# A change to a kernel

A Trainium2 kernel in Tile. Each change is traced through the code before it is run; then its result is given, and at the end why.

## The inputs

From the reference program:

~~~python
D_MODEL = 1024
BATCH = 1
SEQ = 1024
DEPTH = 1
GRID_W = 64
CTX_LEN = 256
MLA_HEADS = 8
QK_NOPE = 128
QK_ROPE = 64
V_DIM = 128
Q_LORA = 384
KV_LORA = 256
ROPE_BASE = 10000.0
ROPE_PAIRS = QK_ROPE // 4
Q_BLOCK = 128
ATTN_SCALE = (QK_NOPE + QK_ROPE) ** -0.5
MLA_WIDTH = MLA_HEADS * V_DIM
ML_HEADS = 4
ML_INNER = 1024
ML_HEAD_DIM = ML_INNER // ML_HEADS
QKV_BLOCK = 4
QKV_NBLK = ML_INNER // QKV_BLOCK
CONV_W = 5
CHUNK = 128
N_EXPERTS = 16
EXPERT_FF = 1024
CAP_FACTOR = 2
EPS = 1e-6
IN_SIZES = (Q_LORA, KV_LORA, QK_ROPE, ML_INNER, ML_INNER, D_MODEL, D_MODEL)
IN_DIM = Q_LORA + KV_LORA + QK_ROPE + 2 * ML_INNER + 2 * D_MODEL
kernel_name = "hybrid_mla_mlstm_ec_moe_dit"
~~~

The reference program's inputs, by name, type and shape:

~~~text
x: float32 [1, 1024, 1024]
c: float32 [1, 1024]
ctx: float32 [1, 256, 1024]
c_ctx: float32 [1024]
w_mod: float32 [1, 1024, 6144]
b_mod: float32 [1, 6144]
norm1: float32 [1, 1024]
w_in: float32 [1, 1024, 4800]
q_norm: float32 [1, 384]
w_uq: float32 [1, 384, 1536]
kv_norm: float32 [1, 256]
w_ukv: float32 [1, 256, 2048]
conv_w: float32 [1, 5, 1024]
conv_b: float32 [1, 1024]
w_qblk: float32 [1, 256, 4, 4]
w_kblk: float32 [1, 256, 4, 4]
w_vblk: float32 [1, 256, 4, 4]
w_gate: float32 [1, 3072, 16]
b_gate: float32 [1, 16]
ml_norm: float32 [1, 1024]
ml_skip: float32 [1, 1024]
w_out: float32 [1, 1024, 1024]
norm2: float32 [1, 1024]
w_router: float32 [1, 1024, 16]
w_e_gate: float32 [1, 16, 1024, 1024]
w_e_up: float32 [1, 16, 1024, 1024]
w_e_down: float32 [1, 16, 1024, 1024]
final_norm: float32 [1024]
~~~

## The kernel

This version passes the check below. Parts that the changes do not touch are left out, as marked.

~~~python
from contextlib import ExitStack
import numpy as np
import concourse.bass as bass
import concourse.tile as tile
from concourse import mybir
import concourse._compat as _compat
def _quiet(msg, *args, **kwargs):
    kwargs.pop("level", None)
_compat.warn_once_per_call_stack = _quiet
_compat.log.warn_once_per_call_stack = _quiet
try:
    bass.log.warn_once_per_call_stack = _quiet
# ... lines 13 to 21 left out
PSUM = bass.MemoryType.PSUM
DRAM = bass.MemoryType.DRAM
P = 128
D = 1024
T = 1024
TC = 256
TA = T + TC
# ... lines 29 to 31 left out
NE = 16
SCALE = (128 + 64) ** -0.5
SEGS = [(0, 512), (512, 512), (1024, 256)]
# ... lines 35 to 44 left out
U_, WK_, KEEP_, FL_, WI_ = 3, 8, 9, 10, 11
N_EARLY, N_LATE, N_HI = 5, 6, 4
N_RAW = N_EARLY + N_LATE
def rows_bcast(ap, n, offset=0):
    return bass.AP(tensor=ap.tensor, offset=ap.offset + offset, ap=[[0, P], [1, n]])
def body(tc, A, out, dbg=None, upto=99):
    nc = tc.nc
    dbg = dbg or {}
    V, S, G, TE = nc.vector, nc.scalar, nc.gpsimd, nc.tensor
    def dump(name, src, dst=None):
        if name in dbg:
            nc.sync.dma_start(dbg[name] if dst is None else dst(dbg[name]), src)
    def mm(o, l, r, start, stop):
        TE.matmul(o, l, r, start=start, stop=stop, skip_group_check=True)
    def split(hi, lo, raw):
        S.copy(hi, raw)
        V.tensor_sub(lo, raw, hi)
    es = ExitStack()
    cp = es.enter_context(tc.tile_pool(name="consts", bufs=1))
    dr = es.enter_context(tc.tile_pool(name="dram", bufs=1, space=DRAM))
# ... lines 65 to 67 left out
    kpe_d = dr.tile([2, P, TA], F32, name="kpe_d")
# ... lines 69 to 81 left out
    ones = cp.tile([P, P], F32, name="ones")
    V.memset(ones, 1.0)
    sq_q = cp.tile([P, 8], F32, name="sq_q")
# ... lines 85 to 88 left out
    def rstd_from(pool, dst, ss, n, tags=None):
# ... lines 90 to 93 left out
        V.tensor_scalar(v, ss, 1.0 / n, EPS, op0=ALU.mult, op1=ALU.add)
# ... lines 95 to 97 left out
        V.scalar_tensor_tensor(v, v, -0.5, t, op0=ALU.mult, op1=ALU.mult)
        V.scalar_tensor_tensor(dst, v, 1.5, t, op0=ALU.add, op1=ALU.mult)
    def rstd_dve(pool, dst, ss, n):
        w = dst.shape[1]
        v = pool.tile([P, w], F32, name=f"rv{w}", bufs=2)
        t = pool.tile([P, w], F32, name=f"rt{w}", bufs=2)
        y = pool.tile([P, w], F32, name=f"ry{w}", bufs=2)
        V.tensor_scalar(v, ss, 1.0 / n, EPS, op0=ALU.mult, op1=ALU.add)
        V.tensor_scalar(y.bitcast(I32), v.bitcast(I32), -0.5, float(0x5f3759df), op0=ALU.mult, op1=ALU.add)
        for k in range(3):
            V.tensor_mul(t, v, y)
            V.scalar_tensor_tensor(t, t, -0.5, y, op0=ALU.mult, op1=ALU.mult)
            V.scalar_tensor_tensor(dst if k == 2 else y, t, 1.5, y, op0=ALU.add, op1=ALU.mult)
# ... lines 111 to 120 left out
    hT = [[hpool.tile([P, 8, n], F32R, name=f"hT{s}_{i}") for i, (o, n) in enumerate(SEGS)] for s in range(2)]
    pw_ = tc.tile_pool(name="pw", bufs=1, reuse_waits="tile")
    pw = pw_.__enter__()
    psm_ = tc.tile_pool(name="psm", bufs=1, space=PSUM, reuse_waits="tile")
    psm = psm_.__enter__()
    whi, wlo = {}, {}
    def load_w(b):
        w = pw.tile([P, 8, P], F32, name="wraw", bufs=2)
        nc.sync.dma_start(w, A["win"][b])
        hi = pw.tile([P, 8, P], F32R, name="whi", bufs=2)
        lo = pw.tile([P, 8, P], F32R, name="wlo", bufs=2)
        split(hi, lo, w)
        whi[b], wlo[b] = hi, lo
    def proj(b, si):
        o, n = SEGS[si]
        ps = psm.tile([P, 512], F32, name="mm", bufs=4)
        for k in range(8):
            mm(ps[:, :n], whi[b][:, k, :], hT[0][si][:, k, :], k == 0, False)
            mm(ps[:, :n], whi[b][:, k, :], hT[1][si][:, k, :], False, False)
            mm(ps[:, :n], wlo[b][:, k, :], hT[0][si][:, k, :], False, k == 7)
        return ps[:, :n]
    with tc.tile_pool(name="p0", bufs=1) as p0, tc.tile_pool(name="ps0", bufs=1, space=PSUM) as ps0:
# ... lines 143 to 150 left out
        def turn_x(si, d, dst):
            for c, dg in enumerate(diag[si]):
                mm(dst[:, c * P:(c + 1) * P], xs[SEGS[si][0] // P + c][:, d * P:(d + 1) * P], dg, True, True)
        diag = {}
        def norms(si):
            o, n = SEGS[si]
            tiles = range(o // P, (o + n) // P)
            ss = p0.tile([P, len(tiles)], F32, name=f"ss{len(tiles)}", bufs=2)
            for c, i in enumerate(tiles):
                jk = p0.tile([P, D], BF16, name="jkx", bufs=1)
                S.activation(jk, xs[i], AF.Square, accum_out=ss[:, c:c + 1])
            rstd_dve(p0, ss, ss, D)
            diag[si] = []
            for c, i in enumerate(tiles):
                dg = p0.tile([P, P], F32, name="dg", bufs=5)
                V.tensor_scalar(dg, ident, ss[:, c:c + 1], None, op0=ALU.mult)
                diag[si].append(dg)
        for i in range(4):
            load_x(i)
        for c in range(2):
            for q in range(2):
# ... lines 172 to 174 left out
                S.copy(sbc[c][:, q * 512:(q + 1) * 512], tp)
        norms(0)
        for d in range(8):
            tp = ps0.tile([P, 512], F32, name="tp", bufs=2)
            turn_x(0, d, tp)
            S.copy(xT[:, d, :], tp)
        mps = [ps0.tile([2, 512], F32, name="mps", bufs=2) for n in range(2)]
        for k in range(8):
            wt = p0.tile([P, D], F32, name="wm", bufs=4)
            nc.sync.dma_start(wt, A["wmod_s"][k * P:(k + 1) * P])
            for c in range(2):
                jk = p0.tile([P, D], BF16, name="jk", bufs=1)
                V.scalar_tensor_tensor(jk, wt, 1.0, sbc[c], op0=ALU.mult, op1=ALU.mult, accum_out=b1[:, k, c:c + 1])
# ... lines 188 to 191 left out
        with tc.issue_after(last.ins):
            load_w(0)
            load_x(4)
            load_x(5)
        for n in range(2):
            S.copy(mrow[:, n * 512:(n + 1) * 512], mps[n])
# ... lines 198 to 200 left out
        V.tensor_tensor(a1, mt, col("bmod", 8, 8)[:, :, None].to_broadcast([P, 8, 2]), op=ALU.add)
        V.scalar_tensor_tensor(a1, a1, 1.0, col("norm1", 0, 8)[:, :, None].to_broadcast([P, 8, 2]),
                               op0=ALU.add, op1=ALU.mult)
        V.tensor_tensor(b1, b1, col("bmod", 0, 8)[:, :, None].to_broadcast([P, 8, 2]), op=ALU.add)
        def hidden(si, d, src):
            n, kind = SEGS[si][1], 0 if si < 2 else 1
# ... lines 207 to 218 left out
        load_w(1)
        load_x(8)
        load_x(9)
        for si in (1, 2):
            norms(si)
            for d in range(8):
                tp = ps0.tile([P, 512], F32, name="tp", bufs=2)
                turn_x(si, d, tp)
                hidden(si, d, tp[:, :SEGS[si][1]])
    if "hT" in dbg:
        for si, (o, n) in enumerate(SEGS):
            for s in range(2):
                nc.sync.dma_start(dbg["hT"][s][:, :, o:o + n], hT[s][si].bitcast(F32))
    xca = xcpool.tile([P, 8, T], F32, name="xca")
    xc = [xca[:, b, :] for b in range(8)]
    with ExitStack() as s1:
        ps1 = s1.enter_context(tc.tile_pool(name="ps1", bufs=1, space=PSUM, reuse_waits="tile"))
        pa_ = tc.tile_pool(name="pa", bufs=1, reuse_waits="tile")
        p1 = pa_.__enter__()
# ... lines 238 to 246 left out
        for b in range(8):
            bt = p1.tile([P, 3, P], F32, name="bt", bufs=2)
            nc.sync.dma_start(bt, A["bdT"][b])
            wps = ps1.tile([P, 512], F32, name="tr", bufs=4)
# ... lines 251 to 256 left out
        for b in range(8):
            if b > 0:
                load_w(b)
# ... lines 260 to 263 left out
            for si, (o, n) in enumerate(SEGS):
                ps = proj(b, si)
                S.copy(xm[:, off[si]:off[si] + n], ps)
            cv = p1.tile([P, TA + 4], F32, name="cv", bufs=2)
            cw = lambda w: col("convw", b * 5 + w)
            V.tensor_scalar(cv, xm[:, 0:TA + 4], cw(0), col("convb", b), op0=ALU.mult, op1=ALU.add)
            for w in range(1, 5):
                V.scalar_tensor_tensor(cv, xm[:, w:w + TA + 4], cw(w), cv, op0=ALU.mult, op1=ALU.add)
# ... lines 272 to 274 left out
            for x in range(2):
                vk = p1.tile([P, 10, P], F32, name=f"vk{x}", bufs=2)
                for q in range(0, 10, 3):
                    m = min(3, 10 - q)
                    tr = ps1.tile([P, 3, 144], F32, name="tr", bufs=4)
# ... lines 280 to 291 left out
        gate_prep(tc, A, pg, ps1, gacc, gat, rows_d, ident, ones)
# ... lines 293 to 295 left out
        p1 = pa_.__enter__()
        sb = p1.tile([P, D], F32, name="sb")
        for k in range(0, 8, 4):
            tr = ps1.tile([P, 512], F32, name="tr", bufs=4)
            for c in range(4):
                TE.transpose(tr[:, c * P:(c + 1) * P], sil[:, k + c, 0:1].to_broadcast([P, P]), ident)
            S.copy(sb[:, k * P:(k + 4) * P], tr)
        for j in range(8):
            sz = p1.tile([P, T], F32, name="sz", bufs=2)
            for w in (2, 0, 1):
                b = 14 + 8 * w + j
                load_w(b)
                if w < 2:
                    sg = p1.tile([P, T], F32, name="sg", bufs=2)
                for si in range(2):
                    o, n = SEGS[si]
                    ps = proj(b, si)
                    if w == 2:
                        S.activation(sz[:, o:o + n], ps, AF.Sigmoid)
                    else:
                        S.activation(sg[:, o:o + n], ps, AF.Sigmoid)
                        if w == 0:
                            V.tensor_mul(sg[:, o:o + n], sg[:, o:o + n], sz[:, o:o + n])
                if w == 0:
                    nc.sync.dma_start(g2_d[j], sg)
                if w == 1:
                    nc.sync.dma_start(g1_d[j], sg)
            for jj in range(4 * j, 4 * j + 4):
                wt = p1.tile([P, D], F32, name="wt", bufs=2)
                nc.sync.dma_start(wt, A["wmod_b"][jj * P:(jj + 1) * P])
                jk = p1.tile([P, D], F32, name="jk", bufs=1)
                V.scalar_tensor_tensor(jk, wt, 1.0, sb, op0=ALU.mult, op1=ALU.mult, accum_out=bcols[:, jj:jj + 1])
        V.tensor_add(bcols, bcols, col("bmod", 16, 32))
        V.tensor_scalar(bcols[:, 16:24], bcols[:, 16:24], 1.0, None, op0=ALU.add)
        V.tensor_mul(bcols[:, 16:24], bcols[:, 16:24], col("norm2", 0, 8))
        pa_.__exit__(None, None, None)
        pa_ = tc.tile_pool(name="pb", bufs=1, reuse_waits="tile")
        p1 = pa_.__enter__()
        qlp = tc.tile_pool(name="qlat", bufs=1, side="right", reuse_waits="tile")
        qlpool = qlp.__enter__()
        qh = qlpool.tile([P, 3, T], F32R, name="qh")
        ql = qlpool.tile([P, 3, T], F32R, name="ql")
        wqp = tc.tile_pool(name="wq", bufs=1, side="right", reuse_waits="tile")
        wq = wqp.__enter__()
        wqr = [wq.tile([P, 2, 3, P], F32, name="wqr")]
# ... lines 341 to 351 stand in the diff
            for si in range(2):
                o, n = SEGS[si]
                ps = proj(8 + j, si)
                if j == 0:
                    S.activation(sums[si], ps, AF.Square)
                else:
                    sq = p1.tile([P, 512], F32, name="lsq", bufs=1)
                    S.activation(sq, ps, AF.Square)
                    V.tensor_add(sums[si], sums[si], sq)
                t = p1.tile([P, 512], F32, name="kt", bufs=2)
                S.activation(t, ps, AF.Copy, scale=col("qnorm", j))
# ... lines 363 to 394 stand in the diff
        def kv_out(si, kr, sq):
            o, n = SEGS[si]
            m = n // P
            kss = ps1.tile([P, 512], F32, name="tr", bufs=4)
            for i in range(m):
                mm(kss[:, i:i + 1], sq[:, i * P:(i + 1) * P], ones[:, 0:1], True, True)
            rs = p1.tile([P, m], F32, name=f"kvrs{m}", bufs=1)
            rstd_dve(p1, rs, kss[:, :m], 256)
            rb = ps1.tile([P, 512], F32, name="tr", bufs=4)
            for i in range(m):
                mm(rb[:, i * P:(i + 1) * P], rs[:, i:i + 1].to_broadcast([P, P]), ident, True, True)
            for j in range(2):
                V.tensor_mul(kr[:, j, :n], kr[:, j, :n], rb[:, :n])
                hi = p1.tile([P, 512], F32R, name="lhi", bufs=2)
                lo = p1.tile([P, 512], F32R, name="llo", bufs=2)
                split(hi[:, :n], lo[:, :n], kr[:, j, :n])
# ... lines 411 to 419 stand in the diff
                    sq = p1.tile([P, 512], F32, name="sqs", bufs=2)
                    S.activation(sq[:, :n], ps, AF.Square)
                else:
                    sq1 = p1.tile([P, 512], F32, name="lsq", bufs=1)
                    S.activation(sq1[:, :n], ps, AF.Square)
# ... lines 425 to 431 stand in the diff
    hp.__exit__(None, None, None)
    p4a_ = tc.tile_pool(name="p4a", bufs=1, reuse_waits="tile")
    ml = Mlstm(tc, A, p4a_.__enter__(), xc, gat, vk_d, g2_d, rows_d, ident, col, rstd_dve)
    with tc.tile_pool(name="pq", bufs=1, reuse_waits="tile") as p1, \
            tc.tile_pool(name="psq", bufs=1, space=PSUM, reuse_waits="tile") as ps1:
        wqr.append(p1.tile([P, 6, 3, P], F32, name="wqr"))
        nc.sync.dma_start(wqr[1], A["wuq_n"][:, 2:8])
        ropeq = p1.tile([P, 8, 2, 64], F32, name="ropeq")
        def cut(h):
            hi = wq.tile([P, 3, P], F32R, name="wqh", bufs=2)
            lo = wq.tile([P, 3, P], F32R, name="wql", bufs=2)
            split(hi, lo, wqr[0][:, h] if h < 2 else wqr[1][:, h - 2])
            return hi, lo
        def queries(h):
            hi, lo = parts.pop(h)
            if h + 1 < HEADS:
                parts[h + 1] = cut(h + 1)
            for si in range(2):
                o, n = SEGS[si]
                ps = ps1.tile([P, 512], F32, name="mm", bufs=5)
                for k in range(3):
                    mm(ps, hi[:, k, :], qh[:, k, o:o + n], k == 0, False)
                    mm(ps, hi[:, k, :], ql[:, k, o:o + n], False, False)
                    mm(ps, lo[:, k, :], qh[:, k, o:o + n], False, k == 2)
                rh = p1.tile([P, 512], F32R, name="rh", bufs=4)
                rl = p1.tile([P, 512], F32R, name="rl", bufs=4)
                split(rh, rl, ps)
                nc.gpsimd.dma_start(qn_d[h, 0][:, o:o + n], rh.bitcast(F32))
                stored = nc.gpsimd.dma_start(qn_d[h, 1][:, o:o + n], rl.bitcast(F32))
            return stored
        def turned(i):
            ps = ps1.tile([P, 512], F32, name="mm", bufs=5)
# ... lines 464 to 468 left out
            t = p1.tile([P, 512], F32, name="kt", bufs=2)
            t2 = p1.tile([P, 512], F32, name="kt2", bufs=2)
# ... lines 471 to 473 left out
            for x in range(4):
                s0, s1 = 16 * x, 16 * (x ^ 1)
                V.tensor_mul(t2.rearrange("p (h f) -> p h f", f=64)[:, :, s0:s0 + 16], ph[:, :, s1:s1 + 16],
                             ropeq[:, i, 1:2, s0:s0 + 16].to_broadcast([P, 8, 16]))
            V.tensor_add(t, t, t2)
            hl = p1.tile([P, 8, 2, 64], F32R, name="qhl", bufs=2)
            tv = t.rearrange("p (h f) -> p h f", f=64)
            S.copy(hl[:, :, 0, :], tv)
            done = V.tensor_sub(hl[:, :, 1, :], tv, hl[:, :, 0, :])
            return hl, done
        def rest(i, hl):
            c = slice(i * P, (i + 1) * P)
            qp = p1.tile([P, 8, P], F32R, name="qp", bufs=2)
            for g in range(2):
                tr = ps1.tile([P, 512], F32, name="tr", bufs=3)
                for x in range(4):
                    TE.transpose(tr[:, x * P:(x + 1) * P],
                                 hl[:, 4 * g + x].rearrange("p a f -> p (a f)").bitcast(F32), ident)
                S.copy(qp[:, 4 * g:4 * g + 4, :], tr.rearrange("p (h n) -> p h n", n=P))
            return nc.gpsimd.dma_start(qp_d[:, :, c].rearrange("h p n -> p h n"), qp.bitcast(F32))
        parts = {0: cut(0)}
        nc.sync.dma_start(ropeq, A["rope_q"])
        before = None
        for h in range(HEADS):
            stored = queries(h)
            if h == 0:
                wph = p1.tile([P, 3, 512], F32R, name="wph")
                wpl = p1.tile([P, 3, 512], F32R, name="wpl")
                split(wph, wpl, wpr)
            with tc.issue_after(stored.ins):
                if h in (0, 3):
                    ml.context(h // 3, nc.gpsimd)
                if h in (1, 4):
                    ml.rows(h // 3, nc.gpsimd)
            if h > 0:
                hl, _ = turned(h - 1)
                if before is not None:
                    rest(h - 2, before)
# ... lines 512 to 522 stand in the diff
        ml.latent(0, nc.gpsimd)
        ml.latent(1, nc.gpsimd)
    wqp.__exit__(None, None, None)
    qlp.__exit__(None, None, None)
    dump("bcols", bcols)
    dump("sq_q", sq_q)
    if "xc" in dbg:
        for b in range(8):
            nc.sync.dma_start(dbg["xc"][b][:, :T], xc[b])
    dump("gat", gat)
    if "lat" in dbg:
        with tc.tile_pool(name="dbg", bufs=1) as dp:
            for nm, t in (("qn", qn_d.rearrange("h s p n -> (h s) p n")), ("qp", qp_d), ("kvlat", kvlat_d.rearrange("s p a b -> s p (a b)")), ("kp", kpe_d), ("g2", g2_d), ("g1", g1_d)):
                for j in range(t.shape[0]):
                    x = dp.tile([P, t.shape[2]], F32, name="dbg" + nm)
                    nc.sync.dma_start(x, t[j])
                    nc.sync.dma_start(dbg[nm][j], x)
    kvp = tc.tile_pool(name="kvp", bufs=1, side="right", reuse_waits="tile")
    kvpool = kvp.__enter__()
    with ExitStack() as s4:
        p4 = s4.enter_context(tc.tile_pool(name="p4", bufs=1, reuse_waits="tile"))
        ps4 = s4.enter_context(tc.tile_pool(name="ps4", bufs=1, space=PSUM, reuse_waits="tile"))
        ml.start(p4, ps4, (0, 1))
        ml.context(2)
        ml.context(3)
        ml.walk((0, 1))
        ml.rows(2)
        ml.rows(3)
        ml.masks(2)
        ml.masks(3)
        ml.latent(2)
        ml.latent(3)
        ml.begin((2, 3))
        ml.start(p4, ps4, (2, 3))
        ml.readouts((0, 1))
        kv = [kvpool.tile([P, 2, TA], F32R, name=f"kv{s}") for s in range(2)]
        kpe = [kvpool.tile([P, TA], F32R, name=f"kpe{s}") for s in range(2)]
        with tc.issue_after(ml.loaded.ins):
            for x in range(2):
                nc.sync.dma_start(kv[x].bitcast(F32), kvlat_d[x])
                nc.sync.dma_start(kpe[x].bitcast(F32), kpe_d[x])
        ml.walk((2, 3))
        ml.readouts((2, 3))
# ... lines 566 to 568 left out
    if "yml" in dbg:
        for b in range(8):
            nc.sync.dma_start(dbg["yml"][b], xc[b])
# ... lines 572 to 575 left out
    attention(tc, A, xc, qn_d, qp_d, kv, kpe, g1_d, ident, sq_q)
    kvp.__exit__(None, None, None)
    if "m" in dbg:
        for b in range(8):
            nc.sync.dma_start(dbg["m"][b], xc[b])
# ... lines 581 to 584 left out
    with tc.tile_pool(name="keep", bufs=1, reuse_waits="tile") as kp, \
            tc.tile_pool(name="early", bufs=1, reuse_waits="tile") as early:
# ... lines 587 to 590 left out
        merge(tc, A, xca, bcols, g2row, aff, thr, W, h2_d, acc_d, ident, rstd_dve, dump)
# ... lines 592 to 596 left out
        moe(tc, A, out, g2row, aff, thr, W, h2_d, acc_d, ident, rstd_dve, dump)
    es.close()
class Weights:
    def __init__(self, nc, A, early, n_early):
        self.nc, self.A, self.early, self.n_early = nc, A, early, n_early
        self.late, self.n_late, self.hi = None, 0, None
        self.raw, self.parts = {}, {}
        self.loaded = self.cut = 0
    def load(self, upto):
        while self.loaded < min(upto, 12 * NE):
            j = self.loaded
            if self.late is None and j >= self.n_early:
# ... lines 609 to 615 left out
    def buffer(self, j):
        r = j % (self.n_early + self.n_late)
        early = self.late is None or r < self.n_early
        p, n, nm = (self.early, self.n_early, "raw_e") if early else (self.late, self.n_late, "raw_l")
        return p.tile([P, 2, D], F32, name=nm, bufs=n)
    def split(self, upto):
        while self.cut < min(upto, 12 * NE):
            j = self.cut
            self.load(j + 1)
            w = self.raw.pop(j)
            hi = self.hi.tile([P, 2, D], F32R, name="hi", bufs=N_HI)
            lo = self.hi.tile([P, 2, D], F32R, name="lo", bufs=N_HI)
            self.nc.scalar.copy(hi, w)
            self.nc.vector.tensor_sub(lo, w, hi)
            self.parts[j] = hi, lo
            self.cut += 1
class Largest:
    def __init__(self, nc, pool, psum, ident):
        self.nc, self.pool, self.psum, self.ident, self.best = nc, pool, psum, ident, None
    def bitonic(self, x, y, s=64):
        V = self.nc.vector
# ... lines 637 to 644 left out
    def both(self, a, b):
# ... lines 646 to 648 left out
    def add(self, cols, tag):
        nc, V, n, m = self.nc, self.nc.vector, cols.shape[1], 64
        tr = self.psum.tile([P, 512], F32, name="so", bufs=1)
# ... lines 652 to 665 left out
        while n > NE:
            n //= 2
            tr = self.psum.tile([P, 512], F32, name="so", bufs=1)
            nc.tensor.matmul(tr[:n, :P], self.ident[:2 * n, n:2 * n], d, start=True, stop=True, skip_group_check=True)
            d = self.bitonic(*self.both(d[:n], tr[:n, :P]))
        return d
    def keep(self, d):
        if self.best is not None:
            d = self.bitonic(*self.both(d, self.best))
        self.best = self.pool.tile([NE, P], F32, name="best", bufs=2)
        self.nc.vector.tensor_copy(self.best, d)
    def last(self, d, dst):
        x, _ = self.both(d, self.best)
        self.nc.vector.tensor_reduce(dst, x, axis=AX.X, op=ALU.min)
def merge(tc, A, xca, bcols, g2row, aff, thr, W, h2_d, acc_d, ident, rstd, dump):
    nc = tc.nc
    V, S, G, TE = nc.vector, nc.scalar, nc.gpsimd, nc.tensor
    def mm(o, l, r, start, stop):
        TE.matmul(o, l, r, start=start, stop=stop, skip_group_check=True)
    with tc.tile_pool(name="p6", bufs=1, reuse_waits="tile") as p6, tc.tile_pool(name="ps6", bufs=1, space=PSUM, reuse_waits="tile") as ps6:
        wh, wl = [], []
        for k in range(0, 8, 2):
            w = W.early.tile([P, 2, D], F32, name="raw_e", bufs=W.n_early)
            nc.sync.dma_start(w, A["wout"][k * P:(k + 2) * P].rearrange("(a p) d -> p a d", p=P))
            for a in range(2):
                wh.append(p6.tile([P, D], F32R, name=f"wh{k + a}"))
                wl.append(p6.tile([P, D], F32R, name=f"wl{k + a}"))
                S.copy(wh[k + a], w[:, a, :])
                V.tensor_sub(wl[k + a], w[:, a, :], wh[k + a])
        M, X, H = {}, {}, {}
        def prep(i):
            c = slice(i * P, (i + 1) * P)
            mh = p6.tile([P, 8, P], F32R, name="mh", bufs=2)
            ml = p6.tile([P, 8, P], F32R, name="ml", bufs=2)
            S.copy(mh, xca[:, :, c])
            V.tensor_sub(ml, xca[:, :, c], mh)
            M[i] = mh, ml
# ... lines 703 to 708 left out
        for r in range(4):
            for q in range(2):
                tr = ps6.tile([P, 512], F32, name="tr", bufs=2)
# ... lines 712 to 714 left out
                S.copy(rows[r][:, q * 512:(q + 1) * 512], tr)
        g1r, sh2, a2, _ = rows
        def project(i, between):
            c = slice(i * P, (i + 1) * P)
            mh, ml = M[i]
# ... lines 720 to 723 left out
            for hf in range(2):
                o = slice(hf * 512, hf * 512 + 512)
                ps = ps6.tile([P, 512], F32, name="mm", bufs=3)
                for k in range(8):
                    mm(ps, mh[:, k, :], wh[k][:, o], k == 0, False)
                    mm(ps, ml[:, k, :], wh[k][:, o], False, False)
# ... lines 730 to 744 left out
        def route(i):
            u, rs = H[i]
            uT = p6.tile([P, 8, P], F32, name="hT", bufs=1)
            for q in range(2):
                tr = ps6.tile([P, 512], F32, name="tr", bufs=2)
# ... lines 750 to 752 left out
                S.copy(uT[:, 4 * q:4 * q + 4, :], tr.rearrange("p (a b) -> p a b", b=P))
# ... lines 754 to 757 left out
            S.copy(ls, lp)
# ... lines 759 to 762 left out
            V.scalar_tensor_tensor(a, lt, rs, shr, op0=ALU.mult, op1=ALU.add)
            V.reduce_max(mx[:, 0:1], a, axis=AX.X)
            V.tensor_scalar(mx[:, 0:1], mx[:, 0:1], -1.0, None, op0=ALU.mult)
            S.activation(a, a, AF.Exp, bias=mx[:, 0:1], accum_out=mx[:, 1:2])
            V.reciprocal(mx[:, 1:2], mx[:, 1:2])
            V.tensor_scalar(a, a, mx[:, 1:2], None, op0=ALU.mult)
        def store_h(i):
            u, rs = H[i]
            V.scalar_tensor_tensor(u, u, rs, sh2, op0=ALU.mult, op1=ALU.add)
# ... lines 772 to 777 left out
        S.copy(shr, lt)
# ... lines 779 to 781 left out
        for i in range(8):
# ... lines 783 to 785 left out
            if i in (4, 6):
                top.keep(top.add(cols({4: 0, 6: 4}[i], i), f"so{i}"))
            if i >= 2:
                W.load(i - 1)
        with tc.high_priority():
            route(7)
            d = top.add(cols(6, 8), "so8")
        with tc.issue_after(top.sorted.ins):
# ... lines 794 to 796 left out
def moe(tc, A, out, g2row, aff, thr, W, h2_d, acc_d, ident, rstd, dump):
    nc = tc.nc
    V, S, G, TE = nc.vector, nc.scalar, nc.gpsimd, nc.tensor
    def mm(o, l, r, start, stop):
        TE.matmul(o, l, r, start=start, stop=stop, skip_group_check=True)
    with ExitStack() as st:
        p7 = st.enter_context(tc.tile_pool(name="p7", bufs=1, reuse_waits="tile"))
        ps7 = st.enter_context(tc.tile_pool(name="ps7", bufs=1, space=PSUM, reuse_waits="tile"))
        W.late, W.n_late, W.hi = p7, N_LATE, p7
# ... lines 806 to 808 left out
        tr = ps7.tile([P, 512], F32, name="tr", bufs=2)
        mm(tr[:, :NE], thr.to_broadcast([NE, P]), ident[:NE, :NE], True, True)
        tb = p7.tile([P, NE], F32, name="tb")
        V.tensor_copy(tb, tr[:, :NE])
        tb = tb[:, None, :].to_broadcast([P, 8, NE])
# ... lines 814 to 818 left out
        V.tensor_tensor(mk[:, :, 0, :], aff, tb, op=ALU.is_gt)
        V.tensor_tensor(mk[:, :, 1, :], aff, tb, op=ALU.is_equal)
        tr = ps7.tile([P, 512], F32, name="tr", bufs=2)
# ... lines 822 to 829 left out
        V.scalar_tensor_tensor(pre[:, 0:8], pre[:, 0:8], 1.0, tt[:, 0], op0=ALU.add, op1=ALU.add)
        V.tensor_mul(pre[:, 0:8], pre[:, 0:8], mk)
        slot = p7.tile([P, 8, NE], F32, name="slot")
        V.scalar_tensor_tensor(slot, pre[:, 0:8, 0, :], -1.0, pre[:, 0:8, 1, :], op0=ALU.add, op1=ALU.add)
# ... lines 834 to 836 left out
        rest = p7.tile([P, 8, NE], F32, name="rest")
# ... lines 838 to 840 left out
        V.tensor_sub(rest, aff, aux[:, :, :, 2])
        V.tensor_copy(aux[:, :, :, 3], rest)
        V.tensor_sub(rest, rest, aux[:, :, :, 3])
        V.tensor_copy(aux[:, :, :, 4], rest)
        gat, idx, xg, xsT, hid = {}, {}, {}, {}, {}
        def pick(e):
# ... lines 847 to 849 left out
            ap = ps7.tile([P, 512], F32, name="tr", bufs=2)
# ... lines 851 to 856 left out
            V.scalar_tensor_tensor(idx[e], ax[:, 0:1], 128.0, ax[:, 1:2], op0=ALU.mult, op1=ALU.add)
# ... lines 858 to 864 left out
        def turn(src, hi, lo, q):
            tr = ps7.tile([P, 512], F32, name="tr", bufs=2)
# ... lines 867 to 869 left out
            S.copy(hi[:, 4 * q:4 * q + 4, :], t3)
            V.tensor_sub(lo[:, 4 * q:4 * q + 4, :], t3, hi[:, 4 * q:4 * q + 4, :])
# ... lines 872 to 875 left out
        def products(j, ps, l, start, stop):
            W.split(j + N_HI)
            W.load(j + N_RAW)
            wh, wl = W.parts.pop(j)
# ... lines 880 to 897 left out
        with tc.issue_after(picked.ins):
            W.split(N_HI)
        pick(1)
        for e in range(NE):
            j = 12 * e
            hd = [p7.tile([P, 8, P], F32R, name=x, bufs=1) for x in ("hh", "hl")]
            hs = []
            for hf in range(2):
# ... lines 906 to 912 left out
                hs.append(act(*ps))
            py = [ps7.tile([P, 512], F32, name=f"py{o}", bufs=1) for o in range(2)]
            if e + 1 < NE:
# ... lines 916 to 922 left out
                for o in range(2):
                    c = slice(o * 512, o * 512 + 512)
                    V.scalar_tensor_tensor(y[:, c], py[o], gat[e], g2row[:, c], op0=ALU.mult, op1=ALU.mult)
                G.indirect_dma_start(out=acc_d, out_offset=bass.IndirectOffsetOnAxis(ap=idx[e][:, :1], axis=0),
                                     in_=y, in_offset=None, compute_op=ALU.add)
# ... lines 928 to 935 left out
            for m in range(4):
                x = W.buffer(12 * NE + m)
                nc.sync.dma_start(x, acc_d[2 * m * P:2 * (m + 1) * P].rearrange("(a p) d -> p a d", p=P))
                xs.append(x)
# ... lines 940 to 946 left out
            def scale(m):
                V.tensor_add(rs[:, 4 * m:4 * m + 4], ss[:, 8 * m:8 * m + 8:2], ss[:, 8 * m + 1:8 * m + 8:2])
                rstd(p7, rs[:, 4 * m:4 * m + 4], rs[:, 4 * m:4 * m + 4], D)
                for i in range(4 * m, 4 * m + 4):
                    x = xs[i // 2][:, i % 2, :]
                    V.scalar_tensor_tensor(x, x, rs[:, i:i + 1], fn, op0=ALU.mult, op1=ALU.mult)
                    stores.append(nc.sync.dma_start(out[i * P:(i + 1) * P], x))
            W.split(12 * NE)
            parts = [W.parts.pop(j + 8 + q) for q in range(4)]
            z = p7.tile([P, D], F32, name="h", bufs=2)
            zs = p7.tile([P, 3], F32, name="zs")
            for o in range(2):
# ... lines 959 to 970 left out
                V.scalar_tensor_tensor(z[:, c], py[o], gat[e], g2row[:, c], op0=ALU.mult, op1=ALU.mult)
# ... lines 972 to 975 left out
            V.scalar_tensor_tensor(z, z, zs[:, 2:3], fn, op0=ALU.mult, op1=ALU.mult)
            own = G.indirect_dma_start(out=out, out_offset=bass.IndirectOffsetOnAxis(ap=idx[e][:, :1], axis=0),
                                       in_=z, in_offset=None)
            for st in stores:
                tc.add_manual_dep(own.ins, st.ins.name, mybir.DependencyInfo(mybir.DependencyClass.Sync, mybir.DependencyReason.DATA),
                                  reason="the last expert's tokens are overwritten")
def attention(tc, A, xc, qn_d, qp_d, kv, kpe, g1_d, ident, sq_q):
    nc = tc.nc
    V, S, G, TE = nc.vector, nc.scalar, nc.gpsimd, nc.tensor
    def mm(o, l, r, start, stop):
        TE.matmul(o, l, r, start=start, stop=stop, skip_group_check=True)
    def split(hi, lo, raw):
        S.copy(hi, raw)
        V.tensor_sub(lo, raw, hi)
    with tc.tile_pool(name="p5", bufs=1, reuse_waits="tile") as p5, tc.tile_pool(name="ps5", bufs=1, space=PSUM, reuse_waits="tile") as ps5:
        vh, vl, K, Q, PT, RS, TH = {}, {}, {}, {}, {}, {}, {}
        def v_proj(pair):
            w = p5.tile([P, 2, 256], F32, name="wv")
            nc.sync.dma_start(w, A["wukv_v"][pair])
            hi = p5.tile([P, 2, 256], F32R, name="wvh")
            lo = p5.tile([P, 2, 256], F32R, name="wvl")
            split(hi, lo, w)
            def part(n):
                ps = ps5.tile([P, 512], F32, name="s", bufs=5)
                for c in range(2):
                    t = slice((2 * n + c) * P, (2 * n + c + 1) * P)
                    o = ps[:, c * 256:(c + 1) * 256]
                    for k in range(2):
                        mm(o, kv[0][:, k, t], hi[:, k, :], k == 0, False)
                        mm(o, kv[1][:, k, t], hi[:, k, :], False, False)
                        mm(o, kv[0][:, k, t], lo[:, k, :], False, k == 1)
                vh[pair, n] = p5.tile([P, 2, 256], F32R, name="vh", bufs=6)
                vl[pair, n] = p5.tile([P, 2, 256], F32R, name="vl", bufs=6)
                split(vh[pair, n], vl[pair, n], ps.rearrange("p (a b) -> p a b", a=2))
            return [lambda n=n: part(n) for n in range(5)]
        def k_proj(h):
            w = p5.tile([P, 2, P], F32, name="wk")
            nc.sync.dma_start(w, A["wukv_k"][h])
            hi = p5.tile([P, 2, P], F32R, name="wkh")
            lo = p5.tile([P, 2, P], F32R, name="wkl")
            split(hi, lo, w)
            K[h] = [p5.tile([P, TA], F32R, name=x, bufs=2) for x in ("kh", "kl")]
            def part(o, n):
                ps = ps5.tile([P, 512], F32, name="s", bufs=5)
                for k in range(2):
                    mm(ps[:, :n], hi[:, k, :], kv[0][:, k, o:o + n], k == 0, False)
                    mm(ps[:, :n], hi[:, k, :], kv[1][:, k, o:o + n], False, False)
                    mm(ps[:, :n], lo[:, k, :], kv[0][:, k, o:o + n], False, k == 1)
                split(K[h][0][:, o:o + n], K[h][1][:, o:o + n], ps[:, :n])
            return [lambda o=o, n=n: part(o, n) for o, n in SEGS]
        def q_load(g):
# ... lines 1027 to 1033 left out
            Q[g].append(g1)
            RS[g] = p5.tile([P, 4, 4], F32, name="rs", bufs=3)
        def scores(g, qi):
# ... lines 1037 to 1044 left out
            for si, (o, n) in enumerate(SEGS):
# ... lines 1046 to 1049 left out
                mm(ps[:, :n], qp[:, c], kpe[0][:, o:o + n], False, False)
                mm(ps[:, :n], qp[:, c], kpe[1][:, o:o + n], False, True)
                V.reduce_max(mx[:, si:si + 1], ps[:, :n], axis=AX.X)
                pss.append(ps)
            V.reduce_max(mx[:, 3:4], mx[:, 0:3], axis=AX.X)
            nb = p5.tile([P, 1], F32, name="nb", bufs=4)
            V.tensor_scalar(nb, mx[:, 3:4], sq_q[:, i:i + 1], -1.0, op0=ALU.mult, op1=ALU.mult)
            for si, (o, n) in enumerate(SEGS):
                S.activation(pt[:, o:o + n], pss[si][:, :n], AF.Exp, bias=nb, scale=sq_q[:, i:i + 1],
                             accum_out=RS[g][:, qi, si:si + 1])
            PT[g, qi] = pt
        def turn(g, kb):
            tr = ps5.tile([P, 512], F32, name="tr", bufs=2)
# ... lines 1063 to 1066 left out
            split(th, tl, tr)
            TH[g, kb] = th, tl
        def values(g, kb, pv):
            h = g // 2
            vc = slice((h % 2) * P, (h % 2 + 1) * P)
            th, tl = TH.pop((g, kb))
# ... lines 1073 to 1081 left out
            tr = ps5.tile([P, 512], F32, name="tr", bufs=2)
# ... lines 1083 to 1088 left out
        NG = 2 * HEADS
# ... lines 1090 to 1100 left out
        for g in range(NG):
# ... lines 1102 to 1108 left out
            late = v_proj(g // 4 + 1) if g % 4 == 3 and g + 1 < NG else []
            pv = ps5.tile([P, 512], F32, name="pv", bufs=1)
            done = 0
            for kb in range(10):
                if kb + LA < 10:
                    turn(g, kb + LA)
                while done < len(fill) * (kb + 1) // 10:
                    fill[done]()
                    done += 1
                values(g, kb, pv)
                if kb == 9:
                    for f in fill[done:]:
# ... lines 1121 to 1124 left out
            for f in late:
                f()
            finish(g, pv)
class Mlstm:
    def __init__(self, tc, A, pa, xc, gat, vk_d, g2_d, rows_d, ident, col, rstd):
        self.tc, self.A, self.pa, self.xc, self.gat = tc, A, pa, xc, gat
        self.vk_d, self.g2_d, self.rows_d, self.ident, self.col, self.rstd = vk_d, g2_d, rows_d, ident, col, rstd
        self.va, self.kt, self.X, self.qT, self.ha, self.C, self.seen = {}, {}, {}, {}, {}, {}, set()
# ... lines 1133 to 1138 left out
        return self.gat[:, k, c:c + 1]
    def mm(self, o, l, r, start, stop):
        self.tc.nc.tensor.matmul(o, l, r, start=start, stop=stop, skip_group_check=True)
    def part(self, h, w, a, b, queue=None):
        nc, pa = self.tc.nc, self.pa if w == "c" else self.pb
        queue = queue or nc.sync
        k = pa.tile([P, b - a, 256], F32, name="k" + w, bufs=2)
        queue.dma_start(k, self.vk_d[1][h][:, a:b, :])
        v = pa.tile([P, b - a, 257], F32, name="v" + w, bufs=2)
        self.loaded = queue.dma_start(v[:, :, :256], self.vk_d[0][h][:, a:b, :])
        nc.gpsimd.memset(v[:, :, 256:257], 1.0)
        for n in range(a, b):
            self.kt[h, n], self.va[h, n] = k[:, n - a, :], v[:, n - a, :]
    def context(self, h, queue=None):
        self.part(h, "c", 8, 10, queue)
    def latent(self, h, queue=None):
        self.part(h, "l", 0, 8, queue)
    def rows(self, h, queue=None):
        for d in range(2):
            X = self.X[h, d] = self.pa.tile([P, 8, P], F32, name="X", bufs=4)
            (queue or self.tc.nc.sync).dma_start(X, rows_bcast(self.rows_d[d, h], T))
    def masks(self, h):
        nc = self.tc.nc
        for d in range(2):
            X = self.X[h, d]
            nc.vector.tensor_add(X, X, self.mask[:, d:d + 1, :].to_broadcast([P, 8, P]))
    def begin(self, pair, psum=None):
# ... lines 1166 to 1172 stand in the diff
            self.features(h)
    def walk(self, pair):
        for j in range(2, 10):
            for h in pair:
                for d in range(2):
                    self.step(h, d, j)
    def readouts(self, pair):
        for h in pair:
            self.readout(h)
    def features(self, h):
        nc, p4, ps4, mm = self.tc.nc, self.p4, self.ps4, self.mm
        V, S, G, TE = nc.vector, nc.scalar, nc.gpsimd, nc.tensor
        A, gc, qT, X, xc, va, kt, ha, C, seen = (self.A, self.g, self.qT, self.X, self.xc, self.va, self.kt, self.ha,
                                                 self.C, self.seen)
        qT[h] = p4.tile([P, 2, T], F32, name="qT", bufs=2)
        kT = p4.tile([P, 2, T], F32, name="kT")
        for x in range(2):
            b = 2 * h + x
            for q in range(2):
                o = slice(q * 512, q * 512 + 512)
                for y in range(2):
                    ps = ps4.tile([P, 512], F32, name="mm", bufs=2)
                    mm(ps, self.wb[:, b, y, :], xc[b][:, o], True, True)
                    S.activation((qT[h], kT)[y][:, x, o], ps, AF.Copy, scale=(1.0, 1.0 / 16)[y])
        for q in range(2):
            st = ps4.tile([P, 4, P], F32, name="st", bufs=1)
            for c in range(4):
# ... lines 1200 to 1202 left out
            for d in range(2):
                e = X[h, d][:, 4 * q:4 * q + 4, :]
                for c in range(4):
                    n = 4 * q + c
                    S.activation(e[:, c, :], e[:, c, :], AF.Exp, bias=gc(U_, d, h, ORDER[d].index(n)))
                V.tensor_mul(e, e, st)
    def step(self, h, d, j, psum=None):
        nc, mm = self.tc.nc, self.mm
        if j >= 2:
            p4, ps4 = self.p4, self.ps4
        V, S, G, TE = nc.vector, nc.scalar, nc.gpsimd, nc.tensor
        A, gc, qT, X, xc, va, kt, ha, C, seen = (self.A, self.g, self.qT, self.X, self.xc, self.va, self.kt, self.ha,
                                                 self.C, self.seen)
        n = ORDER[d][j]
        if j >= 2:
# ... lines 1218 to 1220 left out
            for x in range(2):
                mm(pi[:, :257], qT[h][:, x, n * P:(n + 1) * P], C[h, d][:, x, :], x == 0, x == 1)
            po = ps4.tile([P, 512], F32, name="ab", bufs=3)
            mm(po[:, :257], X[h, d][:, n, :], va[h, n], True, True)
            t = p4.tile([P, 257], F32, name="tb", bufs=4)
            S.activation(t, pi[:, :257], AF.Copy, scale=gc(WI_, d, h, j))
            V.tensor_add(t, t, po[:, :257])
            r = p4.tile([P, 1], F32, name="r", bufs=6)
            V.tensor_scalar(r, t[:, 256:257], -1.0, gc(FL_, d, h, j), op0=ALU.mult, op1=ALU.max)
            V.tensor_max(r, r, t[:, 256:257])
            V.reciprocal(r, r)
            if (h, n) in seen:
                V.scalar_tensor_tensor(ha[h][:, n, :], t[:, :256], r, ha[h][:, n, :], op0=ALU.mult, op1=ALU.add)
            else:
                S.activation(ha[h][:, n, :], t[:, :256], AF.Copy, scale=r)
            seen.add((h, n))
        if j < 9:
            vw = self.pa.tile([P, 257], F32, name="vw", bufs=4)
            S.activation(vw, va[h, n], AF.Copy, scale=gc(WK_, d, h, j))
            Cn = self.pa.tile([P, 2, 257], F32, name="C", bufs=8)
            if psum:
                cps = [psum.tile([P, 512], F32, name="mm", bufs=5)[:, :257] for x in range(2)]
            else:
                both = self.ps4.tile([P, 2, 512], F32, name="c", bufs=1)[:, :, :257]
                cps = [both[:, x, :] for x in range(2)]
            for x in range(2):
                mm(cps[x], kt[h, n][:, x * P:(x + 1) * P], vw, True, True)
            if j == 0:
                V.tensor_copy(Cn[:, 0, :], cps[0])
# ... lines 1250 to 1260 stand in the diff
        A, gc, qT, X, xc, va, kt, ha, C, seen = (self.A, self.g, self.qT, self.X, self.xc, self.va, self.kt, self.ha,
                                                 self.C, self.seen)
        ss = p4.tile([P, 8], F32, name="ss", bufs=2)
        for n in range(8):
            jk = p4.tile([P, 256], BF16, name="jk", bufs=1)
            S.activation(jk, ha[h][:, n, :], AF.Square, accum_out=ss[:, n:n + 1])
        self.rstd(p4, ss, ss, 256)
        for n in range(8):
            V.tensor_scalar(ha[h][:, n, :], ha[h][:, n, :], ss[:, n:n + 1], None, op0=ALU.mult)
        for x in range(2):
            b = 2 * h + x
            g2 = p4.tile([P, T], F32, name="g2", bufs=1)
            nc.sync.dma_start(g2, self.g2_d[b])
            for q in range(2):
                o = q * 512
                xs = p4.tile([P, 512], F32, name="xs", bufs=1)
                S.activation(xs, xc[b][:, o:o + 512], AF.Copy, scale=self.col("mlskip", b))
                tr = ps4.tile([P, 512], F32, name="mm", bufs=2)
                for c in range(4):
                    TE.transpose(tr[:, c * P:(c + 1) * P], ha[h][:, 4 * q + c, x * P:(x + 1) * P], self.ident)
                V.scalar_tensor_tensor(xs, tr, self.col("mlnorm", b), xs, op0=ALU.mult, op1=ALU.add)
                V.tensor_mul(xc[b][:, o:o + 512], xs, g2[:, o:o + 512])
def gate_prep(tc, A, pool, psum, gacc, gat, rows_d, ident, ones):
    nc = tc.nc
    V, S, G, TE = nc.vector, nc.scalar, nc.gpsimd, nc.tensor
    def g4(k):
# ... lines 1287 to 1291 left out
    I, LF, B, U, BT, MP, MX, M, WK, KEEP, FL, TMP = range(12)
    for k, c in ((I, 0), (TMP, 4)):
        V.tensor_copy(g4(k)[:, 2:10, 0, :], gacc[:, 0:8, c:c + 4])
        V.tensor_copy(g4(k)[:, 0:2, 0, :], gacc[:, 8:10, c:c + 4])
        for j, i in enumerate(ORDER[1]):
            V.tensor_copy(g4(k)[:, j, 1, :], gacc[:, i, 8 + c:12 + c])
    f = gat[:, TMP, :]
    V.scalar_tensor_tensor(gat[:, LF, :], f, -1.0, f, op0=ALU.mult, op1=ALU.max)
# ... lines 1300 to 1302 left out
    bps = psum.tile([P, 512], F32, name="tr", bufs=4)
# ... lines 1304 to 1306 left out
    TE.matmul(bps[:, 80:160], ones, gat[:, LF, :], start=True, stop=True, skip_group_check=True)
# ... lines 1308 to 1311 left out
    ups = psum.tile([P, 512], F32, name="tr", bufs=4)
    cm = []
    for d in range(2):
# ... lines 1315 to 1326 left out
        cm.append(w[0][:, o:o + P])
    mps = psum.tile([P, 512], F32, name="tr", bufs=4)
# ... lines 1329 to 1342 left out
    tps = psum.tile([P, 512], F32, name="tr", bufs=4)
    tps2 = psum.tile([P, 512], F32, name="tr", bufs=4)
    for d in range(2):
# ... lines 1346 to 1348 left out
        V.tensor_scalar(mr[:, 1, :], mr[:, 0, :], -1.0, None, op0=ALU.mult)
# ... lines 1350 to 1361 left out
def consts():
# ... lines 1363 to 1379 left out
    sw = np.concatenate([np.arange(16, 32), np.arange(16), np.arange(48, 64), np.arange(32, 48)])
    perm = np.zeros((P, P), np.float32)
    for h in range(2):
        perm[64 * h + sw, 64 * h + np.arange(64)] = 1.0
    c["perm"] = perm
    c["rope_k"] = np.ascontiguousarray(np.stack([np.concatenate([cos.T] * 2), np.concatenate([sin.T] * 2)], 1))
    c["rope_q"] = np.ascontiguousarray(np.stack([cos, sin], 1).reshape(8, P, 2, 64).transpose(1, 0, 2, 3))
    return c
def arrange(inp):
    f = {k: np.asarray(v) for k, v in inp.items()}
    ca = np.ascontiguousarray
    A = {"x": f["x"][0], "ctx": f["ctx"][0]}
# ... lines 1392 to 1404 left out
    q, kv, kr, xm, z, ga, gb = np.split(w, np.cumsum([384, 256, 64, 1024, 1024, 1024]), axis=1)
    wp = np.concatenate([xm, q, kv, kr, kr, z, ga, gb], 1)
# ... lines 1407 to 1439 left out
    A = {k[3:]: nc.dram_tensor(k, v.shape, mybir.dt.from_np(v.dtype), kind="ExternalInput").ap()
         for k, v in arrays.items()}
# ... lines 1442 to 1446 left out
~~~

## The check

Each version is built for the chip and then run in the instruction-level simulator with its race detector on. The run must end, and the outputs must be finite and agree with the reference within bounds. A version can fail by a data race, a semaphore race, a deadlock, NaN or inf, wrong values, a read of memory that it has not written, or a refusal by the build. The simulator fills memory that was never written with NaN and refuses most reads of bytes that still belong to an earlier tile. Tile gives a tile its slot at its first write; tiles of one tag take their slots in the order in which the code first writes them, while other ready work may be reordered; a deadlock over slots is found when the kernel is built.

## Change 1, to the kernel above

~~~diff
--- before.py
+++ after.py
@@ -341,11 +341,6 @@
         wpr = wq.tile([P, 3, 512], F32, name="wpr")
         perm = p1.tile([P, P], F32, name="perm")
         nc.sync.dma_start(perm, A["perm"])
-        ropek = []
-        for si in range(2):
-            ropek.append(p1.tile([P, 2, 512], F32, name="ropek", bufs=2))
-            o, n = SEGS[si]
-            nc.sync.dma_start(ropek[si], A["rope_k"][:, :, o:o + n])
         sums = [p1.tile([P, 512], F32, name="sqs", bufs=2) for si in range(2)]
         for j in range(3):
             load_w(8 + j)
@@ -363,32 +358,6 @@
                 split(qh[:, j, o:o + n], ql[:, j, o:o + n], t)
         nc.sync.dma_start(wqr[0], A["wuq_n"][:, 0:2])
         nc.sync.dma_start(wpr, A["wuq_p"])
-        load_w(13)
-        for si, (o, n) in enumerate(SEGS):
-            ps = proj(13, si)
-            if si == 0:
-                qss = ps1.tile([P, 8], F32, name="tr", bufs=4)
-                for i in range(8):
-                    mm(qss[:, i:i + 1], sums[i // 4][:, (i % 4) * P:(i % 4 + 1) * P], ones[:, 0:1], True, True)
-                rstd_dve(p1, sq_q, qss, 384)
-                V.tensor_scalar(sq_q, sq_q, SCALE, None, op0=ALU.mult)
-            t = p1.tile([P, 512], F32, name="kt", bufs=2)
-            S.copy(t[:, :n], ps)
-            if si < 2:
-                tb = ropek[si]
-                sw = ps1.tile([P, 512], F32, name="tr", bufs=4)
-                mm(sw, perm, t, True, True)
-                t2 = p1.tile([P, 512], F32, name="lsq", bufs=1)
-                V.tensor_mul(t2, sw, tb[:, 1, :])
-                V.tensor_mul(t, t, tb[:, 0, :])
-                V.tensor_add(t, t, t2)
-            hi = p1.tile([P, 512], F32R, name="lhi", bufs=2)
-            lo = p1.tile([P, 512], F32R, name="llo", bufs=2)
-            split(hi[:, :n], lo[:, :n], t[:, :n])
-            nc.gpsimd.dma_start(kpe_d[0][:, o:o + n], hi[:, :n].bitcast(F32))
-            nc.gpsimd.dma_start(kpe_d[1][:, o:o + n], lo[:, :n].bitcast(F32))
-            if "kpe" in dbg:
-                nc.sync.dma_start(dbg["kpe"][:, o:o + n], t[:, :n])
         load_w(11)
         load_w(12)
         late = []
@@ -411,9 +380,15 @@
                 nc.gpsimd.dma_start(kvlat_d[0][:, j, o:o + n], hi[:, :n].bitcast(F32))
                 nc.gpsimd.dma_start(kvlat_d[1][:, j, o:o + n], lo[:, :n].bitcast(F32))
         for si, (o, n) in enumerate(SEGS):
-            kr = p1.tile([P, 2, 512], F32, name="ropek", bufs=2)
+            kr = p1.tile([P, 2, 512], F32, name="kr", bufs=2)
             for j in range(2):
                 ps = proj(11 + j, si)
+                if si == 0 and j == 0:
+                    qss = ps1.tile([P, 8], F32, name="tr", bufs=4)
+                    for i in range(8):
+                        mm(qss[:, i:i + 1], sums[i // 4][:, (i % 4) * P:(i % 4 + 1) * P], ones[:, 0:1], True, True)
+                    rstd_dve(p1, sq_q, qss, 384)
+                    V.tensor_scalar(sq_q, sq_q, SCALE, None, op0=ALU.mult)
                 if late:
                     kv_out(*late.pop())
                 if j == 0:
@@ -425,7 +400,33 @@
                     V.tensor_add(sq[:, :n], sq[:, :n], sq1[:, :n])
                 S.activation(kr[:, j, :n], ps, AF.Copy, scale=col("kvnorm", j))
             late.append((si, kr, sq))
-        kv_out(*late.pop())
+        load_w(13)
+        ropek = []
+        for si in range(2):
+            o, n = SEGS[si]
+            ropek.append(p1.tile([P, 2, 512], F32, name="kr", bufs=2))
+            nc.sync.dma_start(ropek[si], A["rope_k"][:, :, o:o + n])
+        for si, (o, n) in enumerate(SEGS):
+            ps = proj(13, si)
+            if si == 0:
+                kv_out(*late.pop())
+            t = p1.tile([P, 512], F32, name="kt", bufs=2)
+            S.copy(t[:, :n], ps)
+            if si < 2:
+                tb = ropek[si]
+                sw = ps1.tile([P, 512], F32, name="tr", bufs=4)
+                mm(sw, perm, t, True, True)
+                t2 = p1.tile([P, 512], F32, name="lsq", bufs=1)
+                V.tensor_mul(t2, sw, tb[:, 1, :])
+                V.tensor_mul(t, t, tb[:, 0, :])
+                V.tensor_add(t, t, t2)
+            hi = p1.tile([P, 512], F32R, name="lhi", bufs=2)
+            lo = p1.tile([P, 512], F32R, name="llo", bufs=2)
+            split(hi[:, :n], lo[:, :n], t[:, :n])
+            nc.gpsimd.dma_start(kpe_d[0][:, o:o + n], hi[:, :n].bitcast(F32))
+            nc.gpsimd.dma_start(kpe_d[1][:, o:o + n], lo[:, :n].bitcast(F32))
+            if "kpe" in dbg:
+                nc.sync.dma_start(dbg["kpe"][:, o:o + n], t[:, :n])
         pa_.__exit__(None, None, None)
     psm_.__exit__(None, None, None)
     pw_.__exit__(None, None, None)
@@ -512,11 +513,11 @@
                 before = hl
         hl, done = turned(7)
         rest(6, before)
-        with tc.issue_after(done.ins):
+        stored = rest(7, hl)
+        begun = ml.begin((0, 1), ps1)
+        with tc.issue_after(begun.ins):
             ml.masks(0)
             ml.masks(1)
-        stored = rest(7, hl)
-        ml.begin((0, 1), ps1)
     p4b_ = tc.tile_pool(name="p4b", bufs=1, reuse_waits="tile")
     ml.pb = p4b_.__enter__()
     with tc.issue_after(stored.ins):
@@ -1166,7 +1167,8 @@
         for j in range(2):
             for h in pair:
                 for d in range(2):
-                    self.step(h, d, j, psum)
+                    done = self.step(h, d, j, psum)
+        return done
     def start(self, p4, ps4, pair):
         self.p4, self.ps4 = p4, ps4
         for h in pair:
@@ -1250,11 +1252,12 @@
                 S.copy(Cn[:, 1, :], cps[1])
             elif psum:
                 for x in range(2):
-                    V.scalar_tensor_tensor(Cn[:, x, :], C[h, d][:, x, :], gc(KEEP_, d, h, j), cps[x],
-                                           op0=ALU.mult, op1=ALU.add)
+                    done = V.scalar_tensor_tensor(Cn[:, x, :], C[h, d][:, x, :], gc(KEEP_, d, h, j), cps[x],
+                                                  op0=ALU.mult, op1=ALU.add)
             else:
-                V.scalar_tensor_tensor(Cn, C[h, d], gc(KEEP_, d, h, j), both, op0=ALU.mult, op1=ALU.add)
+                done = V.scalar_tensor_tensor(Cn, C[h, d], gc(KEEP_, d, h, j), both, op0=ALU.mult, op1=ALU.add)
             C[h, d] = Cn
+            return done if j > 0 else None
     def readout(self, h):
         nc, p4, ps4, mm = self.tc.nc, self.p4, self.ps4, self.mm
         V, S, G, TE = nc.vector, nc.scalar, nc.gpsimd, nc.tensor
~~~

### Trace

1. Hunks in order.
 - pb head: the two early `ropek` tiles and their sync loads go.
 - Block 13 (k rotary) goes from before blocks 11 and 12; it touches `mm`, `tr`, `kt`, `lsq`, `lhi`, `llo`, `sq_q`, `kpe_d`.
 - kv loop: `kr` is allocated under tag "kr" instead of "ropek"; the `qss` work moves into trip si=0, j=0.
 - After the kv loop: `load_w(13)`, two rope tiles on tag "kr", and the rotary loop with the last `kv_out` inside trip 0.
 - Query phase: `rest(7, hl)` and `begin` go ahead of `masks`, whose anchor becomes `begun`.
 - `begin` returns `done`; `step` returns its last accumulate.

2. Names first. `late` holds (0,…) after trip si=0. Trip si=1 pops it at j=0 and finds it empty at j=1; si=2 pops entry 1. One entry, si=2, remains, so `kv_out(*late.pop())` at rotary trip 0 pops a full list, and only once. `kv_out` has its own local `o, n`, so rotary slices keep (0,512), (512,512), (1024,256). The ropek loop does overwrite `o, n`, but the next `for si, (o, n)` rebinds them.

3. Tag "kr", bufs=2, 2·512·4 = 4096 bytes each, the same size and count as the old "ropek" tag. First writes in order: kr0, kr1, kr2, ropek0, ropek1. kr2 needs kr0 dead. Its last readers are in kv_out(0), written in trip si=1, j=0, while kr2's first write is in trip si=2. That comes later, so it is ordered.
 ropek0 takes kr1's slot, whose last readers are in kv_out(1), at si=2, j=0. Also earlier.
 ropek1 takes kr2's slot, whose last readers are in kv_out(2), and that is written after the ropek1 load. Is this a cycle?

4. Follow kv_out(2). It needs kr2 and sq2, finished in the kv loop; `ones` and `ident`; `tr` tiles; `kvrs2`, `rv2`, `rt2`, `ry2`, `lhi`, `llo`. None needs ropek1. Its stores are `nc.gpsimd.dma_start`. The load of block 13 is written before the rope loads on sync, and kv_out(2) does not use its product anyway. No later "kr" tile exists. The first reader of ropek1 is rotary trip si=1, after kv_out(2). So the wait runs one way: ropek1 on kv_out(2), and kv_out(2) on older work. Since other ready work may be reordered, kv_out(2) may be issued while ropek1 waits. The deadlock suspicion is answered: nothing in `kv_out(2)` depends on ropek1.

5. Tag "sqs", bufs=2: sums[0], sums[1], then sq0, sq1, sq2. sq0's first write, `S.activation(sq[:, :n], ps, AF.Square)`, needs sums[0] dead. Its last readers are the `qss` matmuls i=0..3. These now stand before `if j == 0:` in the same trip, after `proj(11, 0)`. So they precede sq0. sums[1] is read at i=4..7 in the same place and freed before sq1. sq2 takes sq0's slot, freed by kv_out(0) in trip si=1. Had `qss` remained in the late block 13, sq0 would have waited on something behind it; the hunk moved it, so that closes.

6. Weights, bufs=2 for `wraw`, `whi`, `wlo`. The order is now 8, 9, 10, 11, 12, 13. Block 11 takes 9's slot and block 12 takes 10's, both finished in the j loop. `load_w(13)` takes 11's slot, whose last use is `proj(11, 2)` in kv trip 2, written earlier. `proj(13, si)` then finds `whi[13]`. hT is still open, since `hp.__exit__` follows the section.

7. PSUM: psm `mm` 4 banks, ps1 `tr` 4 banks, 8 in all, as before. `tr` order: qss, then kss and rb for each kv_out, then sw, sw. qss is read by `rstd_dve(p1, sq_q, qss, 384)` right after its matmuls, so its bank is released. `proj(13, 0)`'s result waits across kv_out(2), holding one `mm` bank; kv_out takes only `tr`. The S reader of that bank does not wait on kv_out except for engine order. The matmuls use start on whole groups one at a time, and qss's eight single matmuls each start and stop, writing separate columns, so nothing is accumulated across a clear.

8. Other single slots. `lsq`, bufs=1: the last `sq1` is consumed by `V.tensor_add(sq…, sq1…)` before `t2`; t2 at si=0 is read by `V.tensor_add(t, t, t2)` before si=1. `kt`, bufs=2: the query t's are split before. `lhi`/`llo`: kv_out(2) writes two pairs, then three rotary pairs, in code order; the gpsimd stores release them. At si=2 n=256, `t[:, :n]` only is copied, split and stored, so no unwritten half is read.

9. Consumers: `sq_q` is written once, before attention. `kpe_d` is written in full for both halves over 0..1280 before the load `nc.sync.dma_start(kpe[x]…, kpe_d[x])`; it is a pool DRAM tile, so its accesses are tracked. `perm` is still loaded early. `wqr[0]` and `wpr` loads are unchanged.

10. `step` returns. At j=0 `done` is unset, but `return done if j > 0 else None` does not evaluate it. At j=1 with psum, the loop over x assigns it; at j=1..8 without psum the else arm does. At j=9 the function falls off the end, and `walk` ignores the value. `begin((0, 1), ps1)` ends at j=1, h=1, d=1, so `begun` is a VectorE accumulate and `begun.ins` exists. `begin((2, 3))` discards its value.

11. `masks(0)` and `masks(1)` now follow `begun`. Does `begin` read X? In `step`, X is used only under `if j >= 2`; j runs 0 and 1. So the edge from the VectorE adds to `begun` makes no cycle. The rows were loaded at h=1 and h=4 of the queries. The first consumer of masked X is `features`, through `ml.start(p4, ps4, (0, 1))`, written later. The X tiles are in `pa`, still open. Where `self.mask` is filled is left out; moving the masks later cannot put them ahead of it.

12. `stored = rest(7, hl)` is still bound before `issue_after(stored.ins)`. rest(7) uses `tr` (3 banks), begin uses `mm` (5). Each step takes two `mm` banks, released by its VectorE or ScalarE reads. C has bufs=8: eight tiles in begin (4 chains × 2). vw has bufs=4: steps 5..8 reuse slots after the matmuls of steps 1..4. kt and va for the context chunks come from `context(0)` and `context(1)`, issued at h=0 and h=3.

13. Weighing: arithmetic is unchanged, each moved read has its writer earlier, and every tag chain points backward but one. The riskiest access is the ropek1 load into kr2's slot, written ahead of kv_out(2); it closes because kv_out needs nothing behind that load. What remains is a builder refusal over that inverted order. The forecast is a pass.

Verdict before the run: it passes the check (chance of passing: 87 in 100).

### Result

The version passed the check.

## Why change 1 passed

A near version deadlocked:

~~~text
DeadlockException: Deadlock detected!
Tile whi_4030 (needed by I-4032, InstTensorCopy from kernel.py::60) is waiting for a slot of tag 'whi' (without tag= or offset=, a tile's tag is its name) of pool 'pw' (bufs=2); all of that tag's slots are held by whi_3742, whi_3748.
Tile ropek_3752 (needed by I-3804, InstActivation from kernel.py::406) is waiting for a slot of tag 'ropek' (without tag= or offset=, a tile's tag is its name) of pool 'pb' (bufs=2); all of that tag's slots are held by ropek_3526, ropek_3528.
[cut]
~~~

From that version to this one:

~~~diff
--- before.py
+++ after.py
@@ -342,9 +342,4 @@
         perm = p1.tile([P, P], F32, name="perm")
         nc.sync.dma_start(perm, A["perm"])
-        ropek = []
-        for si in range(2):
-            ropek.append(p1.tile([P, 2, 512], F32, name="ropek", bufs=2))
-            o, n = SEGS[si]
-            nc.sync.dma_start(ropek[si], A["rope_k"][:, :, o:o + n])
         sums = [p1.tile([P, 512], F32, name="sqs", bufs=2) for si in range(2)]
         for j in range(3):
@@ -386,5 +381,5 @@
                 nc.gpsimd.dma_start(kvlat_d[1][:, j, o:o + n], lo[:, :n].bitcast(F32))
         for si, (o, n) in enumerate(SEGS):
-            kr = p1.tile([P, 2, 512], F32, name="ropek", bufs=2)
+            kr = p1.tile([P, 2, 512], F32, name="kr", bufs=2)
             for j in range(2):
                 ps = proj(11 + j, si)
@@ -407,4 +402,9 @@
             late.append((si, kr, sq))
         load_w(13)
+        ropek = []
+        for si in range(2):
+            o, n = SEGS[si]
+            ropek.append(p1.tile([P, 2, 512], F32, name="kr", bufs=2))
+            nc.sync.dma_start(ropek[si], A["rope_k"][:, :, o:o + n])
         for si, (o, n) in enumerate(SEGS):
             ps = proj(13, si)
~~~

The easiest place to break is the two-slot tag that the rope tables share with the latent blocks. In this version its first writes run kr(0), kr(1), kr(2), `ropek[0]`, `ropek[1]`. Each of the last three waits for a tile whose readers, the `kv_out` calls, need nothing from the waiter. `ropek[1]`'s load is written before the last `kv_out(*late.pop())`, but that call does not read the table, so the wait runs one way.

The near version loaded both tables first, under tag "ropek", while their readers sat in the rotary loop after the latent loop. The message says so: `ropek_3752`, needed by I-3804 at `S.activation(kr[:, j, :n], ps, ...)`, waits while `ropek_3526` and `ropek_3528` hold both slots. Freeing those needs `proj(13, si)`, hence `whi_4030`, whose two slots `whi_3742` and `whi_3748` hold, likely blocks 11 and 12. Their remaining projections need `mm` banks that the blocked activation must drain. The cut message leaves that bank link likely.

In the kernel before the change, early tables were safe because block 13 consumed them before blocks 11 and 12 began. The rule, from the code and the message: a tile must not wait for a slot whose last reader depends on that tile.

On a chip. No chip run of this version is shown, and a pass in the simulator leaves that open.

The trace in hindsight. The forecast was right. Steps 3 and 4 decided it: they list the order of tag "kr" and show that `kv_out` for trip si=2 needs no rope table. Step 6's `whi` chain (13 takes 11's slot) matches the other tile in the near message.

Step 9 is false: "`sq_q` is written once". It is written twice, by the last pass of `rstd_dve(p1, sq_q, qss, 384)` and by `V.tensor_scalar(sq_q, sq_q, SCALE, ...)`; both precede attention.

The other counts hold on recount. Step 11 rested partly on left-out lines for `self.mask`. The pass settles the builder doubt of step 13: the inverted `ropek[1]` order was accepted.

To carry over. When a consumer block is moved behind a loop, check for tiles it reads that were allocated early under a tag the loop also uses: move their first writes behind the loop as well, and trace what the slot's last reader depends on.
